# Two-layer trunk: four gated sequence-mixing branches and a feed-forward block

A Trainium2 kernel in Tile, and a series of changes to it. Each change is traced through the code, then its result is given.

The kernel keeps the activations of 272 tokens transposed in `h` and runs two layers, each with four mixing branches, an output projection and a feed-forward block. `weights` streams packed blocks in `plan()` order through tag `raw`, splits each into the parts `w1` and `w2`, and `mm` adds three matmul passes into a PSUM tile that the job's `evac` then empties. Branch work that follows a projection is held as generators in `pending`, which `tick` advances by one step per call. The PE is scheduled by hand, so its matmuls run in code order. Tile derives the other waits from reads and writes, and gives each tag a fixed number of slots.

## The inputs

The reference program's inputs, by name, type and shape:

~~~text
x: float32 [1, 256, 1024]
meta: float32 [16, 1024]
w_in: float32 [2, 1024, 17424]
conv_a: float32 [2, 3, 1024]
ssd_conv_w: float32 [2, 4, 2048]
ssd_conv_b: float32 [2, 2048]
ssd_dt_bias: float32 [2, 16]
ssd_a_log: float32 [2, 16]
ssd_d: float32 [2, 16]
ssd_norm: float32 [2, 1024]
w_branch: float32 [2, 4, 1024, 1024]
w_out: float32 [2, 1024, 1024]
w_ffn_in: float32 [2, 1024, 5632]
w_ffn_out: float32 [2, 2816, 1024]
norm_mix_pre: float32 [2, 1024]
norm_mix_post: float32 [2, 1024]
norm_ffn_pre: float32 [2, 1024]
norm_ffn_post: float32 [2, 1024]
~~~

## The kernel

This version passes the check below.

~~~python
import numpy as np
from contextlib import ExitStack
import concourse.bass as bass
import concourse.bacc as _bacc
import concourse.tile as tile
from concourse import mybir
from concourse.bass_utils import run_bass_kernel_spmd
F32 = mybir.dt.float32
F32R = mybir.dt.float32r
BF16 = mybir.dt.bfloat16
AF = mybir.ActivationFunctionType
ALU = mybir.AluOpType
P = 128
D = 1024
KT = 8
NMETA = 16
SEQ = 256
T = NMETA + SEQ
PADROWS = 112
DEPTH = 2
NTMP, NHOLD, NW = 10, 51, 5
BURST = 3
LATE, LATER = 2, 2
XW, XO = 320, 48
PS = {"mm": 4, "sc": 1, "ty": 3}
WARM0, WARM = 13, 8
FF = 2816
FT = FF // P
EPS = 1e-6
A_B, A_C, A_X, S_Z, S_XBC, S_DT = 0, 1024, 2048, 3072, 4096, 6144
R_Q, R_K, R_V, R_G = 6160, 7184, 8208, 9232
B_Q, B_K, B_V, GATE = 10256, 11280, 12304, 13328
STILE = [(0, 128), (128, 128), (256, 16)]
OFF = [0, 272, 416]
WID = 432
BR_CONV, BR_SSD, BR_RET, BR_SB = 0, 1, 2, 3
LNEXP = "natural_log_exp_and_others"
SETS = {AF.Exp: ("exp_and_others", LNEXP), AF.Ln: ("natural_log", LNEXP),
        AF.Tanh: ("exp_and_others", "silu_and_others"), AF.Silu: ("silu_and_others",)}
def plan():
    out = []
    def proj(l, col):
        out.append((("in", l, col), 0, KT))
    for l in range(DEPTH):
        def gu(n, m0=0, m1=KT):
            for m in range(m0, m1):
                proj(l, GATE + n * D + m * P)
                out.append((("br", l, n, m), 0, KT))
        def conv(m0, m1):
            for m in range(m0, m1):
                for base in (A_C, A_X, A_B):
                    proj(l, base + m * P)
        for h in range(8):
            for base in (B_K, B_Q, B_V):
                proj(l, base + h * P)
        conv(0, 2)
        proj(l, S_DT)
        for g in range(4):
            for col in (S_XBC + D + g * P, S_XBC + D + 512 + g * P,
                        S_XBC + 2 * g * P, S_XBC + (2 * g + 1) * P,
                        S_Z + 2 * g * P, S_Z + (2 * g + 1) * P):
                proj(l, col)
            gu(BR_SB, 2 * g, 2 * g + 2)
        for g in range(4):
            for base in (R_K, R_Q, R_V, R_G):
                proj(l, base + 2 * g * P)
                proj(l, base + (2 * g + 1) * P)
        conv(2, 5)
        gu(BR_SSD)
        conv(5, 8)
        gu(BR_RET)
        gu(BR_CONV)
        for m in range(KT):
            out.append((("out", l, m), 0, KT))
        for j in range(FT):
            out.append((("fi", l, j), 0, KT))
            out.append((("fi", l, FT + j), 0, KT))
        for m in range(KT):
            out.append((("fo", l, m), 0, 8))
            out.append((("fo", l, m), 8, 7))
            out.append((("fo", l, m), 15, 7))
    return out
def width(key):
    return 16 if key[0] == "in" and key[2] == S_DT else P
V_NPRE, V_NPOST, V_FPRE, V_FPOST = 0, 8, 16, 24
V_CA = 32
V_CW = 56
V_CB = 120
V_SN = 136
V_SD = 144
V_AL = 152
V_DB = 168
V_N = 169
C_MASK = 0
C_DEC = C_MASK + WID
C_COS = C_DEC + 4 * T
C_SIN = C_COS + T
C_ID = C_SIN + T
C_ONE = C_ID + P
C_NTRI = C_ONE + P
C_NONE = C_NTRI + P
C_UP = C_NONE + P
C_N = C_UP + T
def constants():
    c = np.zeros((P, C_N), np.float32)
    s = np.arange(P)[:, None]
    u = (np.arange(T)[None, :] >= s).astype(np.float32)
    for i, (t0, _) in enumerate(STILE):
        c[:, C_MASK + OFF[i]:C_MASK + OFF[i] + T - t0] = u[:, :T - t0]
    c[:, C_UP:C_UP + T] = u
    c[:, C_MASK:C_MASK + WID] *= 0.25
    rel = np.arange(T)[None, :] - s
    for h in range(4):
        lg = np.log(1.0 - 2.0 ** (-5.0 - h))
        c[:, C_DEC + h * T:C_DEC + (h + 1) * T] = np.where(
            rel >= 0, np.exp(lg * np.maximum(rel, 0)), 0.0) * (256 ** -0.5)
    inv = (np.float32(10000.0) ** (-np.arange(P, dtype=np.float32) / np.float32(P))).astype(np.float32)
    pos = (PADROWS + np.arange(T)).astype(np.float32)
    ang = (inv[:, None] * pos[None, :]).astype(np.float32).astype(np.float64)
    c[:, C_COS:C_COS + T] = np.cos(ang)
    c[:, C_SIN:C_SIN + T] = np.sin(ang)
    c[:, C_ID:C_ID + P] = np.eye(P)
    c[:, C_ONE:C_ONE + P] = 1.0
    c[:, C_NTRI:C_NTRI + P] = -np.tril(np.ones((P, P)))
    c[:, C_NONE:C_NONE + P] = -1.0
    import ml_dtypes
    b = np.zeros((P, 2 * P), np.float32)
    b[:, :P] = np.eye(P)
    b[:, P:] = np.where(s >= np.arange(P)[None, :], -1e30, 0.0)
    return c, b.astype(ml_dtypes.bfloat16)
def pack(x, meta, w_in, conv_a, ssd_conv_w, ssd_conv_b, ssd_dt_bias, ssd_a_log, ssd_d,
         ssd_norm, w_branch, w_out, w_ffn_in, w_ffn_out,
         norm_mix_pre, norm_mix_post, norm_ffn_pre, norm_ffn_post):
    A = lambda a: np.asarray(a, np.float32)
    w_in, w_branch, w_out = A(w_in), A(w_branch), A(w_out)
    w_ffn_in, w_ffn_out = A(w_ffn_in), A(w_ffn_out)
    steps = plan()
    w = np.zeros(sum(n * P * width(key) for key, _, n in steps), np.float32)
    off = 0
    for key, k0, nk in steps:
        kind, l = key[0], key[1]
        if kind == "in":
            col = key[2]
            src = w_in[l][:, col:col + width(key)]
        elif kind == "br":
            src = w_branch[l, key[2]][:, key[3] * P:(key[3] + 1) * P]
        elif kind == "out":
            src = w_out[l][:, key[2] * P:(key[2] + 1) * P]
        elif kind == "fi":
            src = w_ffn_in[l][:, key[2] * P:(key[2] + 1) * P]
        else:
            src = w_ffn_out[l][:, key[2] * P:(key[2] + 1) * P]
        src = src[k0 * P:(k0 + nk) * P].reshape(nk, P, -1).transpose(1, 0, 2)
        w[off:off + src.size].reshape(src.shape)[:] = src
        off += src.size
    hT = np.ascontiguousarray(
        np.concatenate([A(meta), A(x)[0]], axis=0).T.reshape(KT, P, T).transpose(1, 0, 2))
    vec = np.zeros((P, DEPTH, V_N), np.float32)
    for l in range(DEPTH):
        def put(c, a):
            a = A(a).reshape(-1, P).T
            vec[:, l, c:c + a.shape[1]] = a
        put(V_NPRE, norm_mix_pre[l])
        put(V_NPOST, norm_mix_post[l])
        put(V_FPRE, norm_ffn_pre[l])
        put(V_FPOST, norm_ffn_post[l])
        put(V_CA, conv_a[l])
        put(V_CW, ssd_conv_w[l])
        put(V_CB, ssd_conv_b[l])
        put(V_SN, ssd_norm[l])
        put(V_SD, np.repeat(A(ssd_d[l]), 64))
        vec[:, l, V_AL:V_AL + 16] = A(ssd_a_log[l])[None]
        vec[:16, l, V_DB] = A(ssd_dt_bias[l])
    c, b = constants()
    return {"w": w, "hT": hT, "vec": vec.reshape(P, DEPTH * V_N), "cst": c, "cstb": b}
def build(tc, a, depth=DEPTH):
    with ExitStack() as ctx:
        Trunk(ctx, tc, a).run(depth)
class Trunk:
    def __init__(self, ctx, tc, a):
        self.tc, self.nc, self.a = tc, tc.nc, a
        self.sb = ctx.enter_context(tc.tile_pool(name="sb", bufs=1))
        self.ps = ctx.enter_context(tc.tile_pool(name="ps", bufs=1, space=bass.MemoryType.PSUM))
        self.dr = ctx.enter_context(tc.tile_pool(name="dr", bufs=2, space=bass.MemoryType.DRAM))
        self.n = 0
        self.steps = plan()
        self.step = 0
        self.woff = 0
        self.nw = 0
        self.pending = []
        self.last_table = None
        self.set = None
        self.weights_after = {}
    def t(self, tag, shape, bufs, dt=F32):
        self.n += 1
        return self.sb.tile(shape, dt, tag=tag, bufs=bufs, name=f"{tag}_{self.n}")
    def tmp(self):
        return self.t("tmp", [P, T], NTMP)
    def hold(self, dt=F32):
        return self.t("hold", [P, T], NHOLD, dt)
    def wide(self, dt=F32):
        return self.t("wide", [P, WID], 6, dt)
    def psum(self, tag):
        self.n += 1
        return self.ps.tile([P, 512], F32, tag=tag, bufs=PS[tag],
                            name=f"{tag}_{self.n}")
    def table(self, ins):
        if self.last_table is not None:
            self.order(ins, self.last_table)
        self.last_table = ins
    def order(self, ins, before):
        self.tc.add_manual_dep(
            ins.ins, before.ins.name,
            mybir.DependencyInfo(mybir.DependencyClass.NoSync, mybir.DependencyReason.DATA),
            reason="order")
    def act(self, out, in_, f, **kw):
        if self.set not in SETS[f]:
            self.set = SETS[f][0]
        self.table(self.nc.scalar.activation(out, in_, f, **kw))
    def table_set(self, name):
        if self.set != name:
            self.set = name
            self.table(self.nc.scalar.preload_act_table_set(name))
    def weights(self, key):
        nc = self.nc
        k, k0, nk = self.steps[self.step]
        assert k == key, (k, key)
        self.step += 1
        n = nk * P
        with self.tc.high_priority(offset=1000000):
            raw = self.t("raw", [P, KT * P], 3)
            nc.sync.dma_start(
                raw[:, :n],
                self.a["w"][self.woff:self.woff + P * n].rearrange("(p f) -> p f", p=P))
            w1 = self.t("w1", [P, KT * P], NW, F32R)
            w2 = self.t("w2", [P, KT * P], NW, F32R)
            self.nw += 1
            self.loads.pop(self.nw, lambda: None)()
            parts = 4 if self.nw <= 2 else 1
            for i in range(parts):
                c = slice(i * n // parts, (i + 1) * n // parts)
                ins = nc.scalar.activation(w1[:, c], raw[:, c], AF.Copy)
                if self.nw in self.weights_after and i == 0:
                    self.order(ins, self.weights_after.pop(self.nw))
                nc.vector.tensor_tensor(w2[:, c], raw[:, c], w1[:, c].bitcast(F32), ALU.subtract)
        self.woff += P * n
        return w1, w2, k0, nk
    def mm(self, ps, w, k, x1, x2, c0, nk, passes=(0, 1, 2)):
        w1, w2, k0, n = w
        a1 = w1[:, (k - k0) * P:(k - k0 + 1) * P]
        a2 = w2[:, (k - k0) * P:(k - k0 + 1) * P]
        b1, b2 = x1[k][:, c0:T], x2[k][:, c0:T]
        for p in passes:
            a, b = ((a1, b1), (a2, b1), (a1, b2))[p]
            self.nc.tensor.matmul(ps[:, c0:T], a, b, start=(k == 0 and p == 0),
                                  stop=(k == nk - 1 and p == 2))
    def narrow(self, ps, key):
        nc = self.nc
        n = KT * 16
        assert self.steps[self.step][0] == key
        self.step += 1
        with self.tc.high_priority(offset=1000000):
            raw = self.t("raw", [P, KT * P], 3)
            nc.sync.dma_start(
                raw[:, :n], self.a["w"][self.woff:self.woff + P * n].rearrange("(p f) -> p f", p=P))
        self.woff += P * n
        w = self.t("wdt", [P, n], 1)
        nc.vector.tensor_tensor(w.rearrange("p (k m) -> p k m", k=KT),
                                raw[:, :n].rearrange("p (k m) -> p k m", k=KT),
                                self.v(V_NPRE, KT).unsqueeze(2).broadcast_to([P, KT, 16]), ALU.mult)
        for k in range(KT):
            g = 64 * (k % 2)
            nc.tensor.matmul(ps[g:g + 16, :T], w[:, k * 16:(k + 1) * 16], self.h[k],
                             start=(k < 2), stop=(k >= KT - 2))
    def keep_warm(self, n):
        p = self.psum("ty")
        for _ in range(n):
            self.nc.tensor.matmul(p[:, :P], self.ones, self.ones, start=True, stop=True)
    def tick(self):
        for g in list(self.pending):
            if next(g, self) is self:
                self.pending.remove(g)
    def run_jobs(self, jobs, first=0, late=0):
        if first:
            group = jobs[:first]
            self.nw0 = self.nw
            pss = [self.psum("mm" if i < 3 else "sc") for i in range(first)]
            ws = [self.weights(j[0]) for j in group]
            with self.tc.manual_schedule(engines={mybir.EngineType.DVE, mybir.EngineType.Activation}):
                for k in range(KT):
                    add_up = self.operands(k)
                    for passes in ((0, 1), (2,)):
                        for (key, c0, nk, xs, evac), ps, w in zip(group, pss, ws):
                            self.mm(ps, w, k, xs()[0], xs()[1], c0, nk, passes)
                    add_up()
                if not late:
                    with self.tc.high_priority(offset=2000000):
                        self.norm_done()
            waiting = [(j[4], ps) for j, ps in zip(group, pss)]
            if not late:
                with self.tc.high_priority(offset=2000000):
                    for evac, ps in waiting:
                        evac(ps)
        for key, c0, nk, xs, evac in jobs[first:]:
            if late and len(waiting) > late:
                self.norm_done()
                for e, p in waiting:
                    e(p)
                late = 0
            ps = self.psum("mm")
            if width(key) < P:
                self.narrow(ps, key)
                evac(ps)
                continue
            self.tick()
            x1, x2 = xs()
            k = 0
            while k < nk:
                w = self.weights(key)
                for _ in range(w[3]):
                    self.mm(ps, w, k, x1, x2, c0, nk)
                    k += 1
            if late:
                waiting.append((evac, ps))
            else:
                evac(ps)
    def two(self, src, c0, scale=1.0):
        s1, s2 = self.hold(F32R), self.hold(F32R)
        nc = self.nc
        nc.scalar.activation(s1[:, c0:T], src[:, c0:T], AF.Copy, scale=scale)
        if scale == 1.0:
            nc.vector.tensor_tensor(s2[:, c0:T], src[:, c0:T], s1[:, c0:T].bitcast(F32), ALU.subtract)
        else:
            nc.vector.scalar_tensor_tensor(s2[:, c0:T], src[:, c0:T], scale,
                                           s1[:, c0:T].bitcast(F32), ALU.mult, ALU.subtract)
        return s1, s2
    def parts(self, src):
        s1, s2 = (self.t("tmp", [P, T], NTMP, F32R)[:, :src.shape[1]] for _ in range(2))
        self.nc.scalar.activation(s1, src, AF.Copy)
        self.nc.vector.tensor_tensor(s2, src, s1.bitcast(F32), ALU.subtract)
        return s1, s2
    def total(self, out, parts):
        ss = self.psum("ty")[:, :out.shape[1]]
        for i, s in enumerate(parts):
            self.nc.tensor.matmul(ss, self.onesr, s, start=(i == 0), stop=(i == 1))
        self.nc.vector.tensor_copy(out, ss)
    def rstd(self, out, ss, n, load=True):
        if load:
            self.table_set(LNEXP)
        self.act(out, ss, AF.Ln, bias=self.eps[:, 0:1], scale=1.0 / n)
        self.act(out, out, AF.Exp, scale=-0.5)
    def v(self, c, n=1):
        b = self.l * V_N + c
        return self.vec[:, b:b + n]
    def prenorm(self, c0, vcol, ready=None):
        nc = self.nc
        rr = slice(c0, T)
        x1s, x2s = [], []
        ss = []
        def operands(k):
            w = self.v(vcol + k)
            x1, x2 = (self.t(n, [P, XW], KT, F32R)[:, XO - self.c0:XO - self.c0 + T] for n in ("x1", "x2"))
            h = self.h[k]
            if ready is not None:
                scale, add = ready
                if k == 0:
                    scale(0)
                    add(0)
                    scale(1)
            nc.scalar.activation(x1[:, rr], h[:, rr], AF.Copy, scale=w)
            if ready is not None and k + 1 < KT:
                if k + 2 < KT:
                    scale(k + 2)
                add(k + 1)
            nc.vector.scalar_tensor_tensor(x2[:, rr], h[:, rr], w, x1[:, rr].bitcast(F32),
                                           ALU.mult, ALU.subtract)
            sq = self.tmp()
            if ready is None and k < KT - 1:
                ins = nc.gpsimd.tensor_tensor(sq[:, rr], h[:, rr], h[:, rr], ALU.mult)
            else:
                ins = nc.scalar.activation(sq[:, rr], h[:, rr], AF.Square)
            x1s.append(x1)
            x2s.append(x2)
            if k == KT - 1 and ready is not None:
                self.weights_after[self.nw0 + NW] = ins
            if k == 0:
                ss.append(self.psum("ty"))
            if ready is None:
                if k:
                    nc.gpsimd.tensor_tensor(ss[-1][:, rr], ss[-1][:, rr], sq[:, rr], ALU.add)
                else:
                    ss.append(sq)
                return lambda: None
            if k % 2 == 0:
                ss.append(sq)
            else:
                even = ss.pop()
                nc.vector.tensor_tensor(even[:, rr], even[:, rr], sq[:, rr], ALU.add)
                return lambda: nc.tensor.matmul(ss[0][:, rr], self.ones, even[:, rr],
                                                start=(k == 1), stop=(k == KT - 1))
            return lambda: None
        def norm_done():
            if ready is None:
                nc.tensor.matmul(ss[0][:, rr], self.ones, ss[1][:, rr], start=True, stop=True)
            self.rstd(r[:, rr], ss[0][:, rr], D)
            if ready is not None:
                self.weights_after[self.nw0 + NW + LATER] = self.last_table
        r = self.t("rstd", [P, T], 2)
        self.operands, self.norm_done = operands, norm_done
        self.x = (x1s, x2s)
        return r
    def postnorm_evac(self, c0, vcol, m):
        nc = self.nc
        r = slice(c0, T)
        def evac(ps):
            if m == 0:
                self.mix, self.sqsum = [], None
            mx = self.hold()
            sq = self.tmp()
            nc.scalar.activation(sq[:, r], ps[:, r], AF.Square)
            nc.scalar.activation(mx[:, r], ps[:, r], AF.Copy, scale=self.v(vcol + m))
            self.mix.append(mx)
            if m == 0:
                self.sqsum = sq
            elif m < KT - 1:
                s = self.tmp()
                nc.gpsimd.tensor_tensor(s[:, r], self.sqsum[:, r], sq[:, r], ALU.add)
                self.sqsum = s
            else:
                self.sqlast = sq
        return evac
    def postnorm(self, c0):
        nc = self.nc
        r = slice(c0, T)
        ss = self.psum("ty")
        nc.tensor.matmul(ss[:, r], self.ones, self.sqsum[:, r], start=True, stop=False)
        nc.tensor.matmul(ss[:, r], self.ones, self.sqlast[:, r], start=False, stop=True)
        self.keep_warm(WARM)
        rs = self.tmp()
        self.rstd(rs[:, r], ss[:, r], D)
        mix = self.mix
        def scale(m):
            nc.vector.tensor_tensor(mix[m][:, r], mix[m][:, r], rs[:, r], ALU.mult)
        def add(m):
            nc.vector.tensor_tensor(self.h[m][:, r], self.h[m][:, r], mix[m][:, r], ALU.add)
        return scale, add
    def softplus_part(self, z, tmp, bias=None):
        self.nc.scalar.activation(tmp, z, AF.Abs, bias=0.0 if bias is None else bias)
        self.act(tmp, tmp, AF.Exp, scale=-1.0)
        self.act(tmp, tmp, AF.Ln, bias=self.one[:z.shape[0], 0:1])
    def dt(self, ps):
        nc = self.nc
        H = 16
        db = self.v(V_DB)[:H]
        x = self.t("dt", [H, T], 3)
        nc.scalar.activation(x, ps[64:64 + H, :T], AF.Copy)
        nc.vector.tensor_tensor(x, ps[:H, :T], x, ALU.add)
        nc.vector.tensor_tensor(x, x, self.r[:H, :], ALU.mult)
        sp = self.t("dt", [H, T], 3)
        na = self.t("na", [P, H], 1)
        self.table_set(LNEXP)
        self.act(na, self.v(V_AL, 16), AF.Exp)
        self.softplus_part(x, sp, db)
        nc.vector.tensor_scalar(x, x, db, 0.0, ALU.add, ALU.max)
        nc.vector.tensor_tensor(x, x, sp, ALU.add)
        self.dsk = self.t("dsk", [P, 8], 2)
        nc.vector.tensor_scalar(self.dsk, self.v(V_SD, 8), 0.5, None, ALU.mult)
        def tok(src, tag):
            tp = self.psum("ty")
            for i, (t0, n) in enumerate(STILE):
                nc.tensor.transpose(tp[:n, i * H:(i + 1) * H], src[:, t0:t0 + n], self.ident[:H, :H])
            d = self.t(tag, [P, 3, H], 1)
            nc.gpsimd.memset(d, 0.0)
            nc.vector.tensor_copy(d[:, 0:2, :], tp[:, 0:2 * H].rearrange("p (a b) -> p a b", a=2))
            nc.vector.tensor_copy(d[:16, 2, :], tp[:16, 2 * H:3 * H])
            return d
        def rest():
            yield
            yield
            yield
            dt_tok = tok(x, "dt_tok")
            a_tok = self.t("a_tok", [P, 3, H], 1)
            nc.vector.scalar_tensor_tensor(a_tok, dt_tok, -1.0,
                                           na.unsqueeze(1).broadcast_to([P, 3, H]), ALU.mult, ALU.mult)
            self.dt_half = self.t("dt_half", [P, 3, H], 1)
            nc.vector.tensor_scalar(self.dt_half, dt_tok, 0.5, None, ALU.mult)
            yield
            yield
            ap = self.psum("ty")
            for i, (t0, n) in enumerate(STILE):
                nc.tensor.matmul(ap[:H, t0:T], a_tok[:n, i, :], self.upper[:n, :T - t0],
                                 start=(i == 0), stop=(i == 2))
            acs = self.t("dt", [H, T], 3)
            nc.vector.tensor_copy(acs, ap[:H, :T])
            self.n += 1
            self.acs_dram = self.dr.tile([H, T], F32, tag="scr", name=f"scr_{self.n}")
            nc.gpsimd.dma_start(self.acs_dram, acs)
            yield
            yield
            self.acs_tok = tok(acs, "acs_tok")
            self.acs0 = self.load_acs(0)
        self.pending.append(rest())
    def silu2(self, out, v):
        th = self.tmp()
        self.act(th[:, :v.shape[1]], v, AF.Tanh, scale=0.5)
        self.nc.vector.scalar_tensor_tensor(out, th[:, :v.shape[1]], 1.0, v, ALU.add, ALU.mult)
    def conv4(self, ps, ct, out, cs=0):
        nc = self.nc
        xr, v = self.tmp(), self.tmp()
        nc.vector.tensor_tensor(xr[:, cs:T], ps[:, cs:T], self.r[:, cs:T], ALU.mult)
        w = lambda i: self.v(V_CW + 16 * i + ct)
        nc.vector.tensor_scalar(v[:, cs:T], xr[:, cs:T], w(3), self.v(V_CB + ct), ALU.mult, ALU.add)
        for i in range(3):
            s = cs + 3 - i
            nc.vector.scalar_tensor_tensor(v[:, s:T], xr[:, cs:T - 3 + i], w(i), v[:, s:T],
                                           ALU.mult, ALU.add)
        self.silu2(out[:, cs:T], v[:, cs:T])
    def scaled_silu(self, ps, out):
        nc, r = self.nc, slice(self.c0, T)
        v = self.tmp()
        nc.vector.tensor_tensor(v[:, r], ps[:, r], self.r[:, r], ALU.mult)
        self.silu2(out[:, r], v[:, r])
    def jin(self, col, evac, c0=None):
        return (("in", self.l, col), self.c0 if c0 is None else c0, KT, lambda: self.x, evac)
    def ssd_jobs(self, g):
        u = {"xs": [], "z": []}
        self.ssd.append(u)
        def b(ps):
            u["b"] = self.hold()
            self.conv4(ps, 8 + g, u["b"])
        cs = max(self.c0 - 4, 0)
        def c(ps):
            u["c"] = self.hold()
            self.conv4(ps, 12 + g, u["c"], cs)
        def xs(i):
            def f(ps):
                t = self.hold()
                self.conv4(ps, 2 * g + i, t)
                u["xs"].append(t)
            return f
        def z(ps):
            t = self.hold()
            self.scaled_silu(ps, t)
            u["z"].append(t)
        return [self.jin(S_XBC + D + g * P, b, 0),
                self.jin(S_XBC + D + 512 + g * P, c, cs),
                self.jin(S_XBC + 2 * g * P, xs(0), 0),
                self.jin(S_XBC + (2 * g + 1) * P, xs(1), 0),
                self.jin(S_Z + 2 * g * P, z), self.jin(S_Z + (2 * g + 1) * P, z)]
    def regions(self):
        for i, (t0, n) in enumerate(STILE):
            l0 = max(t0, self.c0)
            yield i, t0, n, l0, OFF[i] + l0 - t0
    @staticmethod
    def both(sc, col, n, step=T):
        a = sc[:, col:col + n]
        return bass.AP(a.tensor, a.offset, [a.ap[0], [step, 2], [1, n]])
    def to_tok(self, srcs):
        nc = self.nc
        e = len(srcs)
        p01 = self.psum("ty")
        for i in range(2):
            for j, s in enumerate(srcs):
                nc.tensor.transpose(p01[:, (i * e + j) * P:(i * e + j + 1) * P],
                                    s[:, i * P:(i + 1) * P], self.ident)
        if e == 1:
            p2 = p01[:, 256:512]
        else:
            p2 = self.psum("ty")
        for j, s in enumerate(srcs):
            nc.tensor.transpose(p2[:16, j * P:(j + 1) * P], s[:, 256:T], self.ident)
        return p01, p2
    def load_acs(self, g):
        ab = self.t("acsb", [P, 4, T], 2)
        self.nc.gpsimd.dma_start(ab, self.acs_dram[4 * g:4 * g + 4, :].partition_broadcast(P))
        return ab
    def ssd_mix(self):
        nc, c0 = self.nc, self.c0
        rr = slice(c0, T)
        nab = self.acs0
        for g in range(4):
            u = self.ssd[g]
            b, c, xs, z = u["b"], u["c"], u["xs"], u["z"]
            ab = nab
            sc = self.psum("sc")
            for i, t0, n, l0, o in self.regions():
                nc.tensor.matmul(sc[:n, o:o + T - l0], b[:, t0:t0 + n], c[:, l0:T], start=True, stop=True)
            cb = self.wide()
            nc.vector.tensor_tensor(cb[:, c0:OFF[2]], sc[:, c0:OFF[2]], self.mask[:, c0:OFF[2]], ALU.mult)
            nc.vector.tensor_tensor(cb[:16, OFF[2]:], sc[:16, OFF[2]:WID], self.mask[:16, OFF[2]:], ALU.mult)
            yield
            xdt = self.t("tok", [P, 3, 256], 3)
            p01, p2 = self.to_tok(xs)
            nc.vector.tensor_tensor(
                xdt[:, 0:2, :].rearrange("p s (h e) -> p s h e", h=4),
                p01.rearrange("p (s h e) -> p s h e", s=2, h=4),
                self.dt_half[:, 0:2, 4 * g:4 * g + 4].unsqueeze(3).broadcast_to([P, 2, 4, 64]),
                ALU.mult)
            nc.vector.tensor_tensor(
                xdt[:16, 2, :].rearrange("p (h e) -> p h e", h=4),
                p2[:16, :256].rearrange("p (h e) -> p h e", h=4),
                self.dt_half[:16, 2, 4 * g:4 * g + 4].unsqueeze(2).broadcast_to([16, 4, 64]), ALU.mult)
            def decay(j):
                m = self.wide()
                for i, t0, n, l0, o in self.regions():
                    nc.vector.tensor_scalar(m[:, o:o + T - l0], ab[:, j, l0:T],
                                            self.acs_tok[:, i, 4 * g + j:4 * g + j + 1], 0.0,
                                            ALU.subtract, ALU.min)
                self.act(m[:, c0:WID], m[:, c0:WID], AF.Exp)
                nc.gpsimd.tensor_tensor(m[:, c0:OFF[2]], m[:, c0:OFF[2]], cb[:, c0:OFF[2]], ALU.mult)
                nc.vector.tensor_tensor(m[:16, OFF[2]:], m[:16, OFF[2]:], cb[:16, OFF[2]:], ALU.mult)
                return m
            def mix(i2, ms):
                yp = self.psum("ty")
                for i, t0, n, l0, o in self.regions():
                    for j2 in range(2):
                        j = 2 * i2 + j2
                        nc.tensor.matmul(yp[64 * j2:64 * j2 + 64, l0:T],
                                         xdt[:n, i, 64 * j:64 * j + 64], ms[j2][:n, o:o + T - l0],
                                         start=(i == 0), stop=(i == 2))
                y = xs[i2]
                nc.vector.scalar_tensor_tensor(y[:, rr], y[:, rr], self.dsk[:, 2 * g + i2:2 * g + i2 + 1],
                                               yp[:, rr], ALU.mult, ALU.add)
                nc.gpsimd.tensor_tensor(y[:, rr], y[:, rr], z[i2][:, rr], ALU.mult)
                sq = self.tmp()
                nc.scalar.activation(sq[:, rr], y[:, rr], AF.Square)
                return sq
            m01 = [decay(0), decay(1)]
            yield
            m23 = [decay(2), decay(3)]
            if g < 3:
                nab = self.load_acs(g + 1)
            yield
            sq0 = mix(0, m01)
            yield
            sq1 = mix(1, m23)
            nc.gpsimd.tensor_tensor(sq0[:, rr], sq0[:, rr], sq1[:, rr], ALU.add)
            parts = self.parts(sq0[:, rr])
            yield
            yield
            self.total(self.ms_ssd[:, g, rr], parts)
    def ssd_finish(self, out):
        nc, c0 = self.nc, self.c0
        rr = slice(c0, T)
        half = self.t("half", [P, 8], 2)
        nc.vector.tensor_scalar(half, self.v(V_SN, 8), 0.5, None, ALU.mult)
        self.rstd(self.ms_ssd[:, :, rr], self.ms_ssd[:, :, rr], 4 * 256)
        yield
        for g in range(4):
            for i in range(2):
                y = self.ssd[g]["xs"][i]
                nc.vector.scalar_tensor_tensor(y[:, rr], y[:, rr], half[:, 2 * g + i:2 * g + i + 1],
                                               self.ms_ssd[:, g, rr], ALU.mult, ALU.mult)
                out.append(self.two(y, c0))
                yield
    def sb_jobs(self, h):
        nc, c0 = self.nc, self.c0
        u = []
        def k(ps):
            u.append(self.hold())
            nc.vector.tensor_tensor(u[0], ps[:, :T], self.r, ALU.mult)
        def q(ps):
            u.append(self.hold())
            nc.vector.scalar_tensor_tensor(u[1][:, c0:T], ps[:, c0:T], float(P ** -0.5),
                                           self.r[:, c0:T], ALU.mult, ALU.mult)
        def v(ps):
            u.append(self.hold())
            nc.vector.tensor_tensor(u[2], ps[:, :T], self.r, ALU.mult)
            self.pending.append(self.sb_mix(h, u))
        return [self.jin(B_K + h * P, k, 0), self.jin(B_Q + h * P, q), self.jin(B_V + h * P, v, 0)]
    def sb_mix(self, h, u):
        nc, c0 = self.nc, self.c0
        k, q, vv = u
        yield
        sc = self.psum("sc")
        for i, t0, n, l0, o in self.regions():
            if i == 2:
                nc.tensor.matmul(self.both(sc, 0, P), self.identb,
                                 self.negb.unsqueeze(1).broadcast_to([P, 2, P]),
                                 start=False, stop=False, skip_group_check=True)
                nc.tensor.matmul(sc[:, 416:432], self.identb, self.negb[:, :16],
                                 start=False, stop=False, skip_group_check=True)
            nc.tensor.matmul(sc[:n, o:o + T - l0], k[:, t0:t0 + n], q[:, l0:T],
                             start=(i == 0), stop=False, skip_group_check=True)
        rng = slice(c0, WID)
        sp = self.wide()
        self.softplus_part(sc[:, rng], sp[:, rng])
        nc.vector.scalar_tensor_tensor(sp[:, rng], sc[:, rng], 0.0, sp[:, rng], ALU.max, ALU.add)
        s1, s2 = self.wide(F32R), self.wide(F32R)
        nc.scalar.activation(s1[:, rng], sp[:, rng], AF.Copy)
        nc.vector.tensor_tensor(s2[:, rng], sp[:, rng], s1[:, rng].bitcast(F32), ALU.subtract)
        vt = self.t("tok", [P, 3, 256], 3)
        p01, p2 = self.to_tok([vv])
        nc.vector.tensor_copy(vt[:, 0:2, :P], p01[:, :256].rearrange("p (a b) -> p a b", a=2))
        nc.vector.tensor_copy(vt[:16, 2, :P], p2[:16, :P])
        yield
        yield
        for s in (s1, s2):
            nc.tensor.matmul(sc[:, rng], self.ntri, s[:, rng], start=False, stop=False,
                             skip_group_check=True)
            nc.tensor.matmul(sc[:, 128:272], self.nones, s[:, 272:416], start=False, stop=False,
                             skip_group_check=True)
        for s in (s1, s2):
            nc.tensor.matmul(self.both(sc, 256, 16, 144), self.nones,
                             s[:, 416:432].unsqueeze(1).broadcast_to([P, 2, 16]), start=False, stop=s is s2,
                             skip_group_check=True)
        w = self.wide()
        self.act(w[:, rng], sc[:, rng], AF.Exp)
        yield
        yp = self.psum("ty")
        for i, t0, n, l0, o in self.regions():
            nc.tensor.matmul(yp[:, l0:T], vt[:n, i, :P], w[:n, o:o + T - l0],
                             start=(i == 0), stop=(i == 2))
        self.y_sb[h] = self.two(yp, c0)
    def ret_jobs(self, h):
        nc, c0 = self.nc, self.c0
        u = {"k": [], "q": [], "v": [], "g": []}
        half = []
        def lo(c):
            r = slice(c, T)
            def f(ps):
                a, b = self.tmp(), self.tmp()
                nc.vector.tensor_tensor(a[:, r], ps[:, r], self.cosr[:, r], ALU.mult)
                nc.vector.tensor_tensor(b[:, r], ps[:, r], self.sinr[:, r], ALU.mult)
                half.extend([a, b])
            return f
        def hi(name, cc):
            r = slice(cc, T)
            def f(ps):
                a, b = half
                half.clear()
                c, d = self.hold(), self.hold()
                nc.vector.tensor_tensor(c[:, r], ps[:, r], self.sinr[:, r], ALU.mult)
                nc.vector.tensor_tensor(d[:, r], ps[:, r], self.cosr[:, r], ALU.mult)
                nc.gpsimd.tensor_tensor(c[:, r], a[:, r], c[:, r], ALU.subtract)
                nc.gpsimd.tensor_tensor(d[:, r], b[:, r], d[:, r], ALU.add)
                u[name] = [c, d]
            return f
        def v(ps):
            t = self.hold()
            nc.vector.tensor_tensor(t, ps[:, :T], self.r, ALU.mult)
            u["v"].append(t)
        def g(ps):
            t = self.hold()
            self.scaled_silu(ps, t)
            u["g"].append(t)
            if len(u["g"]) == 2:
                self.ret.append(u["g"])
                self.pending.append(self.ret_mix(h, u))
        lo0, hi0 = R_K + 2 * h * P, R_K + (2 * h + 1) * P
        lo1, hi1 = R_Q + 2 * h * P, R_Q + (2 * h + 1) * P
        return ([self.jin(lo0, lo(0), 0), self.jin(hi0, hi("k", 0), 0),
                 self.jin(lo1, lo(c0)), self.jin(hi1, hi("q", c0))]
                + [self.jin(R_V + (2 * h + i) * P, v, 0) for i in range(2)]
                + [self.jin(R_G + (2 * h + i) * P, g) for i in range(2)])
    def ret_mix(self, h, u):
        nc, c0 = self.nc, self.c0
        rr = slice(c0, T)
        k, q, vs, gs = u["k"], u["q"], u["v"], u["g"]
        yield
        sc = self.psum("sc")
        for i, t0, n, l0, o in self.regions():
            for j in range(2):
                nc.tensor.matmul(sc[:n, o:o + T - l0], k[j][:, t0:t0 + n], q[j][:, l0:T],
                                 start=(j == 0), stop=(j == 1))
        s = self.wide()
        for i, t0, n, l0, o in self.regions():
            nc.vector.tensor_tensor(s[:n, o:o + T - l0], sc[:n, o:o + T - l0],
                                    self.dec[:n, h * T + l0 - t0:h * T + T - t0], ALU.mult)
        vt = self.t("tok", [P, 3, 256], 3)
        p01, p2 = self.to_tok(vs)
        mu = self.t("mu", [P, 3], 2)
        nc.vector.tensor_reduce(mu[:, 0:2], p01.rearrange("p (a b) -> p a b", a=2),
                                mybir.AxisListType.X, ALU.add)
        nc.vector.tensor_reduce(mu[:16, 2:3], p2[:16, :256], mybir.AxisListType.X, ALU.add)
        for i, (t0, n) in enumerate(STILE):
            src = p01[:, i * 256:(i + 1) * 256] if i < 2 else p2[:16, :256]
            nc.vector.tensor_scalar(mu[:n, i:i + 1], mu[:n, i:i + 1], -1.0 / 256, None, ALU.mult)
            nc.scalar.activation(vt[:n, i, :], src, AF.Identity, bias=mu[:n, i:i + 1])
        yield
        yield
        sqs = []
        for j in range(2):
            yp = self.psum("ty")
            for i, t0, n, l0, o in self.regions():
                nc.tensor.matmul(yp[:, l0:T], vt[:n, i, j * P:(j + 1) * P], s[:n, o:o + T - l0],
                                 start=(i == 0), stop=(i == 2))
            sq = self.tmp()
            nc.scalar.activation(sq[:, rr], yp[:, rr], AF.Square)
            nc.vector.tensor_tensor(gs[j][:, rr], yp[:, rr], gs[j][:, rr], ALU.mult)
            sqs.append(sq)
        nc.gpsimd.tensor_tensor(sqs[0][:, rr], sqs[0][:, rr], sqs[1][:, rr], ALU.add)
        parts = self.parts(sqs[0][:, rr])
        yield
        yield
        self.total(self.ms_ret[:, h, rr], parts)
    def ret_finish(self, out):
        nc, c0 = self.nc, self.c0
        rr = slice(c0, T)
        self.rstd(self.ms_ret[:, :, rr], self.ms_ret[:, :, rr], 256)
        yield
        for h in range(4):
            for j in range(2):
                g = self.ret[h][j]
                nc.gpsimd.tensor_tensor(g[:, rr], g[:, rr], self.ms_ret[:, h, rr], ALU.mult)
                out.append(self.two(g, c0, 0.5))
                yield
    def conv_jobs(self, m):
        nc, c0 = self.nc, self.c0
        cs = max(c0 - 2, 0)
        u = []
        def c(ps):
            u.append(self.hold())
            nc.vector.tensor_tensor(u[0][:, cs:T], ps[:, cs:T], self.r2[:, cs:T], ALU.mult)
        def x(ps):
            c, t = u[0], self.hold()
            u.append(t)
            nc.vector.tensor_tensor(c[:, cs:T], ps[:, cs:T], c[:, cs:T], ALU.mult)
            w = lambda i: self.v(V_CA + 8 * i + m)
            nc.vector.tensor_scalar(t[:, cs:T], c[:, cs:T], w(2), None, ALU.mult)
            for i in range(2):
                s = cs + 2 - i
                nc.vector.scalar_tensor_tensor(t[:, s:T], c[:, cs:T - 2 + i], w(i), t[:, s:T],
                                               ALU.mult, ALU.add)
            nc.gpsimd.tensor_tensor(t[:, c0:T], t[:, c0:T], self.r[:, c0:T], ALU.mult)
        def b(ps):
            t = u[1]
            nc.vector.tensor_tensor(t[:, c0:T], ps[:, c0:T], t[:, c0:T], ALU.mult)
            self.y_a.append(self.two(t, c0))
        return [self.jin(A_C + m * P, c, cs), self.jin(A_X + m * P, x, cs), self.jin(A_B + m * P, b)]
    def gate_jobs(self, n, ys, first=False, last=False):
        nc, c0 = self.nc, self.c0
        r = slice(c0, T)
        out = []
        for m in range(KT):
            u = []
            def gate(ps, u=u):
                th = self.tmp()
                u.append(th)
                nc.vector.tensor_tensor(th[:, r], ps[:, r], self.r[:, r], ALU.mult)
                self.act(th[:, r], th[:, r], AF.Tanh, scale=0.5)
            def up(ps, u=u, m=m):
                th = u[0]
                if first:
                    self.merged.append(self.hold())
                    nc.vector.scalar_tensor_tensor(self.merged[m][:, r], th[:, r], 1.0, ps[:, r],
                                                   ALU.add, ALU.mult)
                else:
                    nc.vector.scalar_tensor_tensor(th[:, r], th[:, r], 1.0, ps[:, r],
                                                   ALU.add, ALU.mult)
                    nc.gpsimd.tensor_tensor(self.merged[m][:, r], self.merged[m][:, r], th[:, r],
                                            ALU.add)
                if last:
                    self.merged[m] = self.two(self.merged[m], c0, 0.5)
            out.append(self.jin(GATE + n * D + m * P, gate))
            out.append((("br", self.l, n, m), c0, KT, self.pairs(ys), up))
        return out
    @staticmethod
    def pairs(ys):
        return lambda: ([ys[k][0] for k in range(len(ys))], [ys[k][1] for k in range(len(ys))])
    def ffn(self):
        nc, c0 = self.nc, self.c0
        r = slice(c0, T)
        rs = self.prenorm(c0, V_FPRE, self.postnorm(c0))
        fs, jobs = [], []
        for j in range(FT):
            u = []
            def gate(ps, u=u):
                s = self.tmp()
                u.append(s)
                nc.vector.tensor_tensor(s[:, r], ps[:, r], rs[:, r], ALU.mult)
                self.act(s[:, r], s[:, r], AF.Silu)
                nc.gpsimd.tensor_tensor(s[:, r], s[:, r], rs[:, r], ALU.mult)
            def up(ps, u=u):
                s = u[0]
                nc.vector.tensor_tensor(s[:, r], ps[:, r], s[:, r], ALU.mult)
                fs.append(self.two(s, c0))
            jobs.append((("fi", self.l, j), c0, KT, lambda: self.x, gate))
            jobs.append((("fi", self.l, FT + j), c0, KT, lambda: self.x, up))
        self.run_jobs(jobs, first=BURST)
        self.run_jobs([(("fo", self.l, m), c0, FT, self.pairs(fs), self.postnorm_evac(c0, V_FPOST, m))
                       for m in range(KT)])
    def layer(self, l):
        nc = self.nc
        self.l, self.c0 = l, (0 if l < DEPTH - 1 else NMETA)
        self.r = self.prenorm(0, V_NPRE, self.postnorm(0) if l else None)
        self.r2 = self.t("r2", [P, T], 1)
        self.cosr = self.t("cosr", [P, T], 1)
        self.sinr = self.t("sinr", [P, T], 1)
        self.ms_ssd = self.t("ms_ssd", [P, 4, T], 1)
        self.ms_ret = self.t("ms_ret", [P, 4, T], 1)
        self.merged, self.ssd, self.ret, self.y_a = [], [], [], []
        self.y_sb, y_ret, y_ssd = {}, [], []
        def late(gen, after=()):
            while any(g in self.pending for g in after):
                yield
            yield from gen
        jobs = []
        for h in range(8):
            jobs += self.sb_jobs(h)
        self.run_jobs(jobs[:8], first=BURST if l else 1, late=0 if l else LATE)
        nc.gpsimd.tensor_tensor(self.r2, self.r, self.r, ALU.mult)
        nc.gpsimd.tensor_tensor(self.cosr, self.r, self.cos, ALU.mult)
        nc.gpsimd.tensor_tensor(self.sinr, self.r, self.sin, ALU.mult)
        self.run_jobs(jobs[8:])
        conv = [j for m in range(KT) for j in self.conv_jobs(m)]
        self.run_jobs(conv[:6] + [self.jin(S_DT, self.dt, 0)])
        jobs = []
        gates = self.gate_jobs(BR_SB, self.y_sb, first=True)
        for g in range(4):
            jobs += self.ssd_jobs(g) + gates[4 * g:4 * g + 4]
        self.run_jobs(jobs)
        assert not self.pending
        mix = self.ssd_mix()
        self.pending.append(mix)
        jobs = []
        for h in range(4):
            jobs += self.ret_jobs(h)
        self.run_jobs(jobs)
        self.pending.append(late(self.ssd_finish(y_ssd), [mix]))
        self.pending.append(late(self.ret_finish(y_ret), list(self.pending)))
        self.run_jobs(conv[6:15] + self.gate_jobs(BR_SSD, y_ssd) + conv[15:])
        assert not self.pending
        self.run_jobs(self.gate_jobs(BR_RET, y_ret) + self.gate_jobs(BR_CONV, self.y_a, last=True))
        assert not self.pending
        c0 = self.c0
        self.run_jobs([(("out", l, m), c0, KT, self.pairs(self.merged),
                        self.postnorm_evac(c0, V_NPOST, m))
                       for m in range(KT)])
        self.ffn()
    def run(self, depth):
        nc, a = self.nc, self.a
        self.vec = self.t("vec", [P, DEPTH * V_N], 1)
        cst = self.t("cst", [P, C_N], 1)
        cb = self.t("cstb", [P, 2 * P], 1, BF16)
        nc.scalar.dma_start(self.vec, a["vec"])
        h = self.t("h", [P, KT, T], 1)
        self.h = [h[:, k, :] for k in range(KT)]
        def load_h():
            for k in range(0, KT, 2):
                nc.sync.dma_start(h[:, k:k + 2, :], a["hT"][:, k:k + 2, :])
        def load_cst():
            nc.sync.dma_start(cst, a["cst"])
            nc.sync.dma_start(cb, a["cstb"])
            nc.vector.tensor_copy(self.ntri, cst[:, C_NTRI:C_NTRI + P])
            nc.vector.tensor_copy(self.onesr, cst[:, C_ONE:C_ONE + P])
            nc.vector.tensor_copy(self.nones, cst[:, C_NONE:C_NONE + P])
        self.loads = {1: load_h, 4: load_cst}
        self.mask = cst[:, C_MASK:C_MASK + WID]
        self.dec = cst[:, C_DEC:C_DEC + 4 * T]
        self.cos = cst[:, C_COS:C_COS + T]
        self.sin = cst[:, C_SIN:C_SIN + T]
        self.upper = cst[:, C_UP:C_UP + T]
        self.ident = cst[:, C_ID:C_ID + P]
        self.ones = self.t("ones", [P, P], 1)
        nc.gpsimd.memset(self.ones, 1.0)
        self.ntri = self.t("ntri", [P, P], 1, F32R)
        self.onesr = self.t("onesr", [P, P], 1, F32R)
        self.nones = self.t("nones", [P, P], 1, F32R)
        self.identb, self.negb = cb[:, :P], cb[:, P:]
        self.eps = self.t("eps", [P, 1], 1)
        nc.gpsimd.memset(self.eps, EPS)
        self.one = self.ones[:, 0:1]
        with self.tc.manual_schedule(engines={mybir.EngineType.PE}):
            self.keep_warm(WARM0)
            for l in range(depth):
                self.layer(l)
            scale, add = self.postnorm(self.c0)
            with self.tc.manual_schedule(engines={mybir.EngineType.DVE}):
                scale(0)
                for k in range(KT):
                    if k + 1 < KT:
                        scale(k + 1)
                    add(k)
                    if k % 2:
                        e = (nc.sync, nc.scalar)[k // 2 % 2]
                        e.dma_start(a["outT"][:, k - 1:k + 1, :], h[:, k - 1:k + 1, NMETA:T])
def kernel(x, meta, w_in, conv_a, ssd_conv_w, ssd_conv_b, ssd_dt_bias, ssd_a_log, ssd_d,
           ssd_norm, w_branch, w_out, w_ffn_in, w_ffn_out,
           norm_mix_pre, norm_mix_post, norm_ffn_pre, norm_ffn_post):
    arrays = pack(x, meta, w_in, conv_a, ssd_conv_w, ssd_conv_b, ssd_dt_bias, ssd_a_log, ssd_d,
                  ssd_norm, w_branch, w_out, w_ffn_in, w_ffn_out,
                  norm_mix_pre, norm_mix_post, norm_ffn_pre, norm_ffn_post)
    nc = _bacc.Bacc("TRN2", target_bir_lowering=False, num_devices=1)
    aps = {n: nc.dram_tensor(n, v.shape, mybir.dt.from_np(v.dtype), kind="ExternalInput").ap()
           for n, v in arrays.items()}
    aps["outT"] = nc.dram_tensor("outT", (P, KT, SEQ), F32, kind="ExternalOutput").ap()
    with tile.TileContext(nc) as tc:
        build(tc, aps)
    res = run_bass_kernel_spmd(nc, [arrays], core_ids=[0])
    out = np.asarray(res.results[0]["outT"])
    return np.ascontiguousarray(out.transpose(2, 1, 0)).reshape(1, SEQ, D)
~~~

## The check

Each version is built for the chip and then run in the instruction-level simulator with its race detector on. The run must end, and the outputs must be finite and agree with the reference within bounds. A version can fail by a data race (a PSUM bank conflict among them), a semaphore race, a deadlock, NaN or inf, wrong values, a read of memory that it has not written, or a refusal by the build. The simulator fills memory that was never written with NaN and refuses most reads of bytes that still belong to an earlier tile. Tile gives a tile its slot at its first write; tiles of one tag take their slots in the order in which the code first writes them, while other ready work may be reordered; a deadlock over slots is found when the kernel is built.

## Change 1, to the kernel above

~~~diff
--- before.py
+++ after.py
@@ -488,10 +488,10 @@
             yield
             ap = self.psum("ty")
             for i, (t0, n) in enumerate(STILE):
-                nc.tensor.matmul(ap[:H, t0:T], a_tok[:n, i, :], self.upper[:n, :T - t0],
+                nc.tensor.matmul(ap[:H, t0:T], a_tok[:n, i, :], self.mask[:n, :T - t0],
                                  start=(i == 0), stop=(i == 2))
             acs = self.t("dt", [H, T], 3)
-            nc.vector.tensor_copy(acs, ap[:H, :T])
+            nc.vector.tensor_scalar(acs, ap[:H, :T], 4.0, None, ALU.mult)
             self.n += 1
             self.acs_dram = self.dr.tile([H, T], F32, tag="scr", name=f"scr_{self.n}")
             nc.gpsimd.dma_start(self.acs_dram, acs)
~~~

The change feeds the cumulative-sum matmuls in `dt` from `self.mask` in place of `self.upper`, and copies `ap` to `acs` with a multiplication by 4.0. Two things are to be checked: whether the first `T - t0` columns of `self.mask` equal a quarter of `self.upper` in each used row, and whether the factor 4.0 reaches `acs` before `acs_dram` and `acs_tok` are made from it.

`constants` writes `u[:, :T - t0]` at `C_MASK + OFF[i]` for each entry of `STILE`. With `OFF[0]` equal to 0 and `T` equal to 272, columns 0 to 271 of the mask hold the whole of `u`, and the next block starts only at 272. `C_UP` holds the same `u`, and `c[:, C_MASK:C_MASK + WID] *= 0.25` touches the 432 mask columns alone. The three matmuls take 272, 144 and 16 columns from column 0, on 128, 128 and 16 rows. All of these lie in the first block, so each moving operand is exactly a quarter of the former one.

The matmul with `i == 0` starts the group and covers all of `ap[:H, :T]`; the other two add to it. The `tensor_scalar` is the only reader of `ap` and the only writer of `acs`. The `dma_start` into `acs_dram` and `tok(acs, "acs_tok")` both follow it and read `acs`, so Tile makes them wait for that write. Both factors are powers of two, so the scaling loses no bits and the sums return at full size.

Verdict: it passes the check.

Result: the version passed the check.

## Change 2, to the kernel above

~~~diff
--- before.py
+++ after.py
@@ -367,6 +367,7 @@
                     scale(0)
                     add(0)
                     scale(1)
+            x1, x2 = (self.t(n, [P, XW], KT, F32R)[:, XO - self.c0:XO - self.c0 + T] for n in ("x1", "x2"))
             nc.scalar.activation(x1[:, rr], h[:, rr], AF.Copy, scale=w)
             if ready is not None and k + 1 < KT:
                 if k + 2 < KT:
@@ -415,7 +416,7 @@
         def evac(ps):
             if m == 0:
                 self.mix, self.sqsum = [], None
-            mx = self.hold()
+            mx = self.t("x1", [P, XW], KT)[:, :T]
             sq = self.tmp()
             nc.scalar.activation(sq[:, r], ps[:, r], AF.Square)
             nc.scalar.activation(mx[:, r], ps[:, r], AF.Copy, scale=self.v(vcol + m))
~~~

The change requests a second `x1`, `x2` pair in `operands`, after the first `scale` and `add` calls, and takes `mx` from tag `x1` instead of from `hold`. Two things are to be checked: whether the pair requested first and never written holds no slot, and whether `add(k)` has made the last read of `mix[k]` before `operands(k)` needs its `x1` slot.

The second request rebinds `x1` and `x2` ahead of `nc.scalar.activation(x1[:, rr], ...)`. The copy, the subtraction and both `append` calls therefore use the second pair. No line writes the first pair, and a tile takes its slot at its first write, so that pair holds none. The 8 slots of `x1` serve only the `mx` tiles and the `x1` tiles of the second pair.

The `mx` tiles are first written during the `out` and `fo` jobs, which multiply `merged` and `fs`. The last matmuls on `self.x` come earlier in the PE's order, so the 8 older `x1` tiles are released. The tiles `mix[0]` to `mix[7]` then hold every slot, and `add(k)` is the last reader of `mix[k]`. `operands(0)` issues `add(0)` before its copy, and `operands(k)` issues `add(k + 1)` while `k + 1 < KT`, so `add(k)` precedes each write of the k-th `x1` tile. `add(k)` needs `scale(k)` and `rs`, and the earlier DVE work ahead of it needs no `x1` tile numbered k or higher, so no circle forms. `evac`, `scale` and `add` all use the same columns `c0:T`.

Verdict: it passes the check.

Result: the version passed the check.

## Change 3, on top of change 1

~~~diff
--- before.py
+++ after.py
@@ -18,10 +18,10 @@
 T = NMETA + SEQ
 PADROWS = 112
 DEPTH = 2
-NTMP, NHOLD, NW = 10, 51, 5
+NTMP, NHOLD, NW = 10, 44, 5
 BURST = 3
 LATE, LATER = 2, 2
-XW, XO = 320, 48
+XW, XO, HO = 320, 48, 16
 PS = {"mm": 4, "sc": 1, "ty": 3}
 WARM0, WARM = 13, 8
 FF = 2816
@@ -197,7 +197,7 @@
     def tmp(self):
         return self.t("tmp", [P, T], NTMP)
     def hold(self, dt=F32):
-        return self.t("hold", [P, T], NHOLD, dt)
+        return self.t("hold", [P, XW], NHOLD, dt)[:, HO - self.c0:HO - self.c0 + T]
     def wide(self, dt=F32):
         return self.t("wide", [P, WID], 6, dt)
     def psum(self, tag):
@@ -359,7 +359,6 @@
         ss = []
         def operands(k):
             w = self.v(vcol + k)
-            x1, x2 = (self.t(n, [P, XW], KT, F32R)[:, XO - self.c0:XO - self.c0 + T] for n in ("x1", "x2"))
             h = self.h[k]
             if ready is not None:
                 scale, add = ready
@@ -367,6 +366,7 @@
                     scale(0)
                     add(0)
                     scale(1)
+            x1, x2 = (self.t(n, [P, XW], KT, F32R)[:, XO - self.c0:XO - self.c0 + T] for n in ("x1", "x2"))
             nc.scalar.activation(x1[:, rr], h[:, rr], AF.Copy, scale=w)
             if ready is not None and k + 1 < KT:
                 if k + 2 < KT:
@@ -415,7 +415,7 @@
         def evac(ps):
             if m == 0:
                 self.mix, self.sqsum = [], None
-            mx = self.hold()
+            mx = self.t("x1", [P, XW], KT)[:, :T]
             sq = self.tmp()
             nc.scalar.activation(sq[:, r], ps[:, r], AF.Square)
             nc.scalar.activation(mx[:, r], ps[:, r], AF.Copy, scale=self.v(vcol + m))
~~~

The change widens `hold` tiles to `XW` with a `c0`-dependent offset, cuts `NHOLD` to 44, moves `mx` to tag `x1`, and requests `x1`, `x2` later in `operands`. Two things are to be checked: whether `add(k)` last reads `mix[k]` before `operands(k)` needs its `x1` slot, and whether 44 slots cover the `hold` tiles alive together through the `BR_SB` gates and `ssd_jobs`.

`evac` writes `mix[k]` into tag `x1`, `scale(k)` rewrites it and `add(k)` reads it last. `operands(0)` issues `add(0)` before its copy, and `operands(k)` issues `add(k + 1)` while `k + 1 < KT`, so each of the 8 `x1` slots is freed ahead of its next tile. That place holds.

In layer 0, `y_sb` keeps 16 `hold` tiles until the `br` matmuls of `m = 7`, and `y_a` keeps 4 for `BR_CONV`. Each `g` adds 6 from `ssd_jobs`, read only by generators started after this `run_jobs`, and 2 for `merged`. After `g = 2` that is 16 + 4 + 3 × 8 = 44, every slot.

`silu2` for `b` of `g = 3` therefore cannot write. `b`, `c`, two `xs` and the first `z` each keep `v` and `th`, which takes all 10 `tmp` slots. The second `z` and gate 6 get no `tmp`; with `br` 6 and gate 7 they keep the 4 `mm` slots. The PE, in code order, has no `mm` slot for `br` 7, whose matmuls are the last readers of `y_sb`. The circle is closed.

Verdict: it deadlocks.

Result: the version deadlocked.

~~~text
DeadlockException: Deadlock detected!
Tile acs_tok_1987_11486 (needed by I-11487, InstMemset from kernel.py::473) is waiting for a slot of tag 'acs_tok' of pool 'sb' (bufs=1); all of that tag's slots are held by acs_tok_341_1820.
Tile acsb_630_3463 (needed by I-3464, InstDMACopy from kernel.py::575) is waiting for a slot of tag 'acsb' of pool 'sb' (bufs=2); all of that tag's slots are held by acsb_342_1824, acsb_577_3172.
[cut]
~~~
